# A change to a kernel

A Trainium2 kernel in raw Bass. Each change is traced through the code before it is run; then its result is given, and at the end why.

## The inputs

From the reference program:

~~~python
D_MODEL = 1024
BATCH = 1
SEQ = 256
DEPTH = 1
MLA_HEADS = 8
MLA_NOPE_DIM = 64
MLA_ROPE_DIM = 32
MLA_V_DIM = 64
MLA_Q_RANK = 256
MLA_KV_RANK = 128
MLA_WIDTH = MLA_HEADS * MLA_V_DIM
MOBA_HEADS = 8
MOBA_HEAD_DIM = 64
MOBA_WIDTH = MOBA_HEADS * MOBA_HEAD_DIM
MOBA_BLOCK = 256
MOBA_TOPK = 3
MOBA_Q_CHUNK = 16
ATTN_Q_BLOCK = 128
ROPE_THETA = 10000.0
EPS = 1e-6
N_BRANCHES = 2
IN_SIZES = (MLA_Q_RANK, MLA_KV_RANK, MLA_ROPE_DIM, MLA_WIDTH,
            MOBA_WIDTH, MOBA_WIDTH, MOBA_WIDTH, MOBA_WIDTH, N_BRANCHES * D_MODEL)
D_IN = MLA_Q_RANK + MLA_KV_RANK + MLA_ROPE_DIM + MLA_WIDTH + 4 * MOBA_WIDTH + N_BRANCHES * D_MODEL
DEPTH_2 = 2
N_MIXERS = 2
N_NSA_LAYERS = (DEPTH_2 + 1) // 2
N_DIFF_LAYERS = DEPTH_2 // 2
HEAD_DIM = 64
ROPE_DIM = HEAD_DIM // 4
ROPE_THETA_2 = 500000.0
NSA_HEADS = D_MODEL // HEAD_DIM
NSA_GROUPS = 4
NSA_HPG = NSA_HEADS // NSA_GROUPS
CMP_BLOCK = 32
CMP_STRIDE = 16
CMP_HIDDEN = 2 * HEAD_DIM
SEL_BLOCK = 64
SEL_TOPK = 16
def setup_inputs(seed=0):
    out = dict(first_inputs(seed))
    for name, value in second_inputs(seed + 1).items():
        if name != "x":
            out[name + "_2"] = value
    return out
def setup_inputs(seed=0):
    import zlib
    import numpy as np
    out = dict(_drawn_inputs(seed))
    spreads = {}
    factors = {'b_ada': 4.206,
     'g_post': 3.764,
     'g_q_lat': 8.0,
     'g_kv_lat': 4.502,
     'b_merge': 8.0,
     'ln_mix_g_2': 8.0,
     'ln_mlp_g_2': 2.907,
     'b_ada_2': 2.736,
     'nsa_b_gate_2': 8.0,
     'nsa_q_gain_2': 8.0,
     'nsa_k_gain_2': 8.0,
     'nsa_pe_k_2': 8.0,
     'nsa_pe_v_2': 3.619,
     'diff_q_gain_2': 8.0,
     'diff_k_gain_2': 8.0,
     'diff_lk1_2': 3.637,
     'diff_lq2_2': 8.0,
     'diff_lk2_2': 8.0,
     'diff_subln_g_2': 173.413}
    for name, (base, spread) in spreads.items():
        noise = np.random.default_rng([zlib.crc32(name.encode()), seed]).standard_normal(out[name].shape)
        drawn = base * np.exp(spread * noise) if base else spread * noise
        out[name] = __import__('jax').numpy.asarray(drawn.astype(out[name].dtype))
    for name, factor in factors.items():
        out[name] = (out[name] * factor).astype(out[name].dtype)
    return out
~~~

## The kernel

This version passes the check below. Parts that the changes do not touch are left out, as marked.

~~~python
from contextlib import ExitStack
import math
import numpy as np
import concourse.bass as bass
from concourse import mybir
from concourse.alu_op_type import AluOpType as ALU
ACT = mybir.ActivationFunctionType
AX = mybir.AxisListType
F32 = mybir.dt.float32
F32R = mybir.dt.float32r
I32 = mybir.dt.int32
P = 128
S = 256
M = S // P
D = 1024
# ... lines 16 to 18 left out
RING = 4
SLOT = 2048
PART = 1024
PARTS = 3
# ... lines 23 to 27 left out
DVE_JOBS = ("merge", "w_o_mla", "w_o_moba", "nsa_out", "diff_out", "mlp_out0", "mlp_out1")
class Plan:
    def __init__(self):
        self.chunks = []
        self.jobs = []
        self.parts = []
        self.last_part = []
        self.pair_at = {}
        self.works = {}
# ... lines 37 to 39 left out
        self.turned = {"act": 0, "dve": 0}
        self.turned_after = {}
        self.pt_of_unit = []
        self.copied = {"act": 0, "dve": 0}
        self.copied_after = {}
# ... lines 45 to 50 stand in the diff
    def pair(self, stage, weight, kt, c0, n, lhs="hT", lhs0=0, T=False, key=None):
        spec = dict(stage=stage, lhs=lhs, lhs0=lhs0, n=n, T=T, key=c0 if key is None else key, parts=[])
        for k0 in range(0, kt, 4):
            c = self.chunk(weight, k0, min(4, kt - k0), c0, n)
# ... lines 55 to 61 stand in the diff
        self.pair_at[(stage, spec["key"])] = len(self.last_part) - 1
    def work(self, stage, n, by="both"):
        self.works[stage] = self.n_works
        for i in range(n):
            w = self.n_works + i
            if by == "units":
                self.n_units += 1
                self.work_free.append(("probs_ready", self.n_units))
                continue
            who = ("act", "dve")[w % 2] if by == "both" else by
            self.turned[who] += 1
            self.work_free.append(("turned_" + who, self.turned[who]))
        self.n_works += n
        self.turned_after[stage] = dict(self.turned)
def make_plan():
    p = Plan()
    p.pair("lat", "w_in", DT, 0, 416)
    for i, name in enumerate(("q_mb", "k_mb", "v_mb")):
        p.pair(name, "w_in", DT, 928 + 512 * i, 512, key=0)
    for n0, n in ((0, 512), (512, 256)):
        p.pair("uq", "w_uq", 2, n0, n, lhs="latT")
    for n0 in (0, 512):
        p.pair("ukv", "w_ukv", 1, n0, 512, lhs="latT", lhs0=2)
    for name, c0 in (("z_mla", 416), ("z_mb", 2464)):
        p.pair(name, "w_in", DT, c0, 512, key=0)
    for i in range(4):
        p.pair("merge", "w_in", DT, 2976 + 512 * i, 512, key=512 * i)
    for name, lhs0 in (("w_o_mla", 0), ("w_o_moba", 4)):
        for n0 in (0, 512):
            p.pair(name, name, 4, n0, 512, lhs0=lhs0)
    for n0 in (0, 512):
        p.pair("w_out", "w_out", DT, n0, 512)
    for layer, (first, n_first, mix_out) in enumerate((("nsa_in", 2608, "nsa_out"), ("diff_in", 3072, "diff_out"))):
        for n0 in range(0, n_first, 512):
            p.pair(first, first, DT, n0, min(512, n_first - n0))
        if layer == 0:
            p.cmp_chunk = [p.chunk(w, 0, 16, 0, 128) for w in ("ck1", "cv1")]
        for n0 in (0, 512):
            p.pair(mix_out, mix_out, DT, n0, 512)
        for f in range(8):
            p.pair("mlp_in%d" % layer, "mlp_in%d" % layer, DT, 512 * f, 512, T=True)
        for n0 in (0, 512):
            p.pair("mlp_out%d" % layer, "mlp_out%d" % layer, 32, n0, 512, lhs="hidT")
    for stage, n, by in (
            ("cols", 1, "dve"), ("x0", 4, "act"), ("latT", 2, "dve"), ("mbqT", 2, "both"), ("mbkT", 2, "both"),
            ("mb", 8, "units"), ("mlaT", 8, "both"), ("mla", 8, "units"), ("uT", 4, "dve"), ("yT", 4, "dve"),
            ("x1", 4, "act"), ("cmpin", 4, "dve"), ("hid", 2, "dve"), ("kv_cmp", 2, "dve"), ("kcT", 1, "dve"),
# ... lines 109 to 119 left out
    for job in p.jobs:
        who = job["by"] = "dve" if job["stage"] in DVE_JOBS else "act"
        p.copied[who] += 1
        p.job_free.append(("copied_" + who, p.copied[who]))
# ... lines 124 to 131 stand in the diff
    def spread(pieces, a, b):
        halves = [2 * n + h for n in pieces for h in range(2)]
        for i, h in enumerate(halves):
            p.half_after[h] = a + i * (b - a) // len(halves)
    def first_part(stage, key=0):
# ... lines 137 to 143 stand in the diff
    p.piece_sum = {}
    for n in range(4, 30):
        p.piece_sum.setdefault(p.half_after[2 * n + 1] + 2, []).append(n)
    last_of = {c: q for q, (c, _, _, _) in enumerate(p.parts)}
    after = {}
    for h in range(8, 60):
        taken = p.half_after.get(h - ADA_RING, 0)
        fit = [c for c in sorted(last_of) if c - RING in last_of and last_of[c - RING] <= p.half_after[h] + PARTS]
        late = [c for c in fit if last_of[c - RING] >= taken + PARTS]
        after.setdefault(late[0] if late else max(fit, default=0), []).append(h)
    at, moved = 0, {}
    for h in range(8, 60):
        at = max(at, next(c for c, hs in after.items() if h in hs))
        moved.setdefault(at, []).append(h)
    after = moved
    p.loads = [("ada", h) for h in range(8)]
    for c in range(len(p.chunks)):
        p.loads.append(("w", c))
        p.loads += [("ada", h) for h in after.get(c, [])]
    return p
def build(nc, t_in, out):
    plan = make_plan()
    jobs, works = plan.jobs, plan.works
    with ExitStack() as ctx:
# ... lines 168 to 173 left out
        sem = Named()
        bank = [ctx.enter_context(nc.psum_tensor("bank%d" % i, [P, 512], F32)) for i in range(8)]
        ring = sb("ring", [P, RING, SLOT])
        high = sb("weight_high", [P, PARTS, PART], F32R)
        low = sb("weight_low", [P, PARTS, PART], F32R)
# ... lines 179 to 181 left out
        hT = [sb("hT_" + part, [P, DT, S], F32R) for part in ("high", "low")]
# ... lines 183 to 190 left out
        hidT = [over("hidT_" + part, [P, 32, S], 32 * S * i) for i, part in enumerate(("high", "low"))]
        latT = [over("latT_" + part, [P, 3, S], A_ACT + (18 + 3 * i) * S) for i, part in enumerate(("high", "low"))]
        scrA = sb("scratch_a", [P, M, D])
        gate = sb("gates", [P, 3, D])
# ... lines 195 to 208 left out
        tiny = sb("tiny", [P, 880])
        pos_i = sb("pos_i", [P, 2, M], I32)
# ... lines 211 to 220 left out
        q_gain, k_gain = tiny[:, 0:64], tiny[:, 64:256].rearrange("p (a d) -> p a d", d=64)
        dq_gain, dk_gain, sub_gain = tiny[:, 256:320], tiny[:, 320:384], tiny[:, 384:512]
        b_gate, lqk = tiny[:, 512:560], tiny[:, 560:816].rearrange("p (a d) -> p a d", d=64)
        inv_freq = tiny[:, 816:872]
# ... lines 225 to 227 left out
        lat = act[:, 0:832].rearrange("p (m n) -> p m n", m=M)
# ... lines 229 to 231 left out
        merge = act[:, 2880:6976].rearrange("p (m n) -> p m n", m=M)
        qk_mb = act[:, 6976:9024].rearrange("p (a m n) -> p a m n", a=2, m=M)
        y_rows = act[:, 6976:9024].rearrange("p (m n) -> p m n", m=M)
        v_mb = scrA[:, 1, :].rearrange("p (m h d) -> p m h d", m=M, h=8)
        qT_mb, kT_mb = qk[:, 0:4, :], qk[:, 4:8, :]
        qT_mla, kT_mla = qk[:, 8:16, :], qk[:, 16:24, :]
        b_merge = scrB
# ... lines 239 to 249 left out
        hid = small[:, 0:120].rearrange("p (a n) -> p a n", a=2)
# ... lines 251 to 254 left out
        w_c2 = sb("w_c2", [P, 2, 64])
# ... lines 256 to 268 left out
        def part_words(q):
            c, k, nk, _ = plan.parts[q]
            n = plan.chunks[c][4]
            return ring[:, c % RING, k * n:(k + nk) * n], nk * n
        weights = {k: t_in[k][0].rearrange("(t p) n -> p t n", p=P) for k in
                   ("w_in", "w_uq", "w_ukv", "w_o_mla", "w_o_moba", "w_out", "w_ada")}
        for name, src, i in (("nsa_in", "nsa_w_in_2", 0), ("nsa_out", "nsa_w_out_2", 0), ("diff_in", "diff_w_in_2", 0),
# ... lines 276 to 278 left out
            weights[name] = t_in[src][i].rearrange("(t p) n -> p t n", p=P)
        ada2 = [t_in["w_ada_2"][i].rearrange("(t p) n -> p t n", p=P) for i in range(2)]
# ... lines 281 to 289 left out
        def piece_use(n):
            if n < 6:
                part, half = n // 2, n % 2
                return ("gate", 0, 512 * half) if part == 2 else ("col", 0, part, 4 * half, C_BADA + 4 * n)
            layer, q = (n - 6) // 12, (n - 6) % 12
            part, half = q // 2, q % 2
            if part in (2, 5):
                return "gate", (1 + 2 * layer + part // 5) % 3, 512 * half
# ... lines 298 to 308 left out
        def spread(ap, shape):
            return ap.to_broadcast(shape)
        def turned(eng, stage):
            for who in ("act", "dve"):
                eng.wait_ge(sem["turned_" + who], plan.turned_after[stage][who])
        def copied(eng, stage):
            for who in ("act", "dve"):
                if plan.copied_after[stage][who]:
                    eng.wait_ge(sem["copied_" + who], plan.copied_after[stage][who])
        pair_of = [p for p, q in enumerate(plan.last_part) for _ in range(q - (plan.last_part[p - 1] if p else -1))]
        def stage_parts(stage):
            return [q for q, p in enumerate(pair_of) if jobs[2 * p]["stage"] == stage]
        def beside_parts(name, step):
            parts = {"mb": stage_parts("z_mla") + stage_parts("z_mb"), "mla": stage_parts("merge")}.get(name, [])
            per = -(-len(parts) // 10)
            mine = parts[per * step:per * (step + 1)]
# ... lines 325 to 328 left out
        def _(sp):
            r = 0
            for src in (t_in["c"][0], t_in["c_2"][0], t_in["g_pre"][0], t_in["b_ada"][0, 0:2048],
                        t_in["ln_mix_g_2"].rearrange("a n -> (a n)"), t_in["ln_mlp_g_2"].rearrange("a n -> (a n)"),
                        t_in["g_q_lat"][0], t_in["g_kv_lat"][0]):
                n = src.shape[0] // P
                sp.dma_start(vec_rows[r:r + n, :], src.rearrange("(r n) -> r n", n=P)).then_inc(sem["rows_in"], 16)
                r += n
            for name in ("nsa_pe_k_2", "nsa_pe_v_2"):
                sp.dma_start(vec_rows[r:r + 16, :], t_in[name][0].rearrange("(r a) d -> r (a d)", a=2))\
                    .then_inc(sem["rows_in"], 16)
                r += 16
            for layer in range(2):
                for half_ in range(2):
                    q = 32 * layer + 16 * half_
                    sp.dma_start(vec_rows2[q:q + 16, :], t_in["b_ada_2"][layer, 3072 * half_:3072 * half_ + 2048]
                                .rearrange("(r n) -> r n", n=P)).then_inc(sem["rows_in"], 16)
            for kind, n in plan.loads:
# ... lines 347 to 354 stand in the diff
                    if n == 4:
                        sp.dma_start(x[:, :, :], t_in["x"][0].rearrange("(m p) n -> p m n", p=P))\
                            .then_inc(sem["x_in"], 16)
                    src, c0 = piece_source(n // 2)
                    if n >= ADA_FIRST + ADA_RING:
                        sp.wait_ge(sem["ada_used"], n - ADA_RING + 1)
                    k = 4 * (n % 2)
                    sp.dma_start(ada_slot(n), src[:, k:k + 4, c0:c0 + 512]).then_inc(sem[ada_arrived(n)[0]], 16)
            for m in range(M):
                sp.wait_ge(sem["x_done4"], m + 1)
                sp.dma_start(out[0, m * P:(m + 1) * P, :], x[:, m, :]).then_inc(sem["stored"], 16)
            sp.wait_ge(sem["stored"], 16 * M)
        @block.tensor
        def _(pe):
            def reduce_piece(n):
# ... lines 370 to 373 left out
                if use[0] == "gate":
# ... lines 375 to 380 left out
            def bank_for(j):
                if j >= 3:
                    name, value = plan.job_free[j - 3]
                    pe.wait_ge(sem[name], value)
                return bank[j % 3]
            def run_part(q):
                c, _, nk, k_w = plan.parts[q]
                p = pair_of[q]
# ... lines 389 to 395 stand in the diff
                    j = 2 * p + half
                    b = bank_for(j) if first else bank[j % 3]
                    for k in range(nk):
                        a = job["lhs0"] + k_w + k
                        begin, end = first and k == 0, last and k == nk - 1
                        if job["T"]:
                            for i in range(2):
                                f = (2 * half + i) * P
                                for s_, (w, v) in enumerate(((wh, ah), (wh, al), (wl, ah))):
# ... lines 405 to 407 left out
                        else:
                            t = slice(half * P, (half + 1) * P)
                            for s_, (v, w) in enumerate(((ah, wh), (ah, wl), (al, wh))):
                                mm = pe.matmul(b[:, 0:n], v[:, a, t], w[:, k, :],
                                               start=begin and s_ == 0, stop=end and s_ == 2)
                    if half == 0 and last:
# ... lines 414 to 420 left out
            def work_bank(w):
                if w >= 2:
                    name, value = plan.work_free[w - 2]
                    pe.wait_ge(sem[name], value)
                return bank[4 + w % 2]
            def turn(stage, src, n_tiles, ready=None, per=2, rows=P):
                for i in range(0, n_tiles, per):
                    w = works[stage] + i // per
                    b = work_bank(w)
                    for k in range(i, min(i + per, n_tiles)):
                        for m in range(M):
                            if ready is not None and m + (i > 0) * M < M and k == i:
                                pe.wait_ge(sem[ready], m + 1)
                            s = src(k, m)
                            o = (k - i) * S + m * P
                            mm = pe.transpose(b[0:s.shape[-1], o:o + P], s, ident[:, :])
                    mm.then_inc(sem["work_ready"], 1)
            def scores(name, i, q, kk):
                w = works[name] + i
                b = work_bank(w)
                pe.matmul(b[:, 0:P], q[:, 0:P], kk[:, 0:P], start=True, stop=True)
                pe.matmul(b[:, P:384], q[:, P:S], kk[:, 0:S], start=True, stop=True).then_inc(sem["work_ready"], 1)
# ... lines 443 to 482 left out
            pe.transpose(bank[4][:, 128:192], vec_rows2[:, :], ident[0:64, 0:64]).then_inc(sem["work_ready"], 1)
# ... lines 484 to 512 left out
            for a in range(2):
                pe.wait_ge(sem["u_ready"], a + 1)
                for i in range(2):
# ... lines 516 to 521 left out
                    mm.then_inc(sem["work_ready"], 1)
# ... lines 523 to 532 left out
            for a in range(2):
                pe.wait_ge(sem["kv_doubled"], 1)
                for i in range(2):
# ... lines 536 to 541 left out
                    mm.then_inc(sem["work_ready"], 1)
            for a in range(2):
                pe.wait_ge(sem["turned_dve"], plan.work_free[works["cmpin"] + 2 * a + 1][1])
                c = plan.cmp_chunk[a]
                pe.wait_ge(sem["chunk_in%d" % (c % RING)], 16 * (c // RING + 1))
# ... lines 547 to 553 left out
                mm.then_inc(sem["work_ready"], 1)
            pe.wait_ge(sem["turned_dve"], plan.work_free[works["hid"]][1])
            pe.wait_ge(sem["w_c2_in"], 32)
            b = work_bank(works["kv_cmp"])
            pe.matmul(b[0:60, 0:64], hid[:, 0, :], w_c2[:, 0, :], start=True, stop=True).then_inc(sem["work_ready"], 1)
# ... lines 559 to 563 left out
            mm.then_inc(sem["work_ready"], 1)
            pe.wait_ge(sem["k_cmp_ready"], 1)
            b = work_bank(works["kcT"])
            pe.transpose(b[:, 0:60], k_cmp2[0:60].rearrange("p a d -> p (a d)"), ident[0:60, 0:60])\
                .then_inc(sem["work_ready"], 1)
# ... lines 569 to 572 left out
            for m in range(M):
                for odd in range(2):
# ... lines 575 to 579 left out
                    mm.then_inc(sem["work_ready"], 1)
            for m in range(M):
# ... lines 582 to 585 left out
                mm.then_inc(sem["work_ready"], 1)
            for m in range(M):
                pe.wait_ge(sem["turned_act"], plan.work_free[works["cmpT"] + m][1])
                pe.wait_ge(sem["turned_dve"], plan.work_free[works["kv_cmp"] + 1][1])
                for f in range(2):
                    b = work_bank(works["cmpO"] + 2 * m + f)
                    pe.matmul(b[:, :], pcT[0:120, m, f, :], blockV[0:120, f].rearrange("p h d -> p (h d)"),
                              start=True, stop=True).then_inc(sem["work_ready"], 1)
# ... lines 594 to 630 left out
        def _(act_e):
# ... lines 632 to 634 left out
            def turn_out(stage, i, put):
                w = works[stage] + i
                if w % 2 == 0:
                    e.wait_ge(sem["work_ready"], w + 1)
# ... lines 639 to 644 left out
            def high_out(stage, i, dst, scale=1.0):
                w = works[stage] + i
                e.wait_ge(sem["work_ready"], w + 1)
# ... lines 648 to 657 left out
            def split_high(q):
# ... lines 659 to 661 left out
                e.wait_ge(sem["chunk_in%d" % (c % RING)], 16 * (c // RING + 1))
                if q >= PARTS:
                    e.wait_ge(sem["part_done"], q - PARTS + 1)
                src, n = part_words(q)
                e.activation(high[:, q % PARTS, 0:n], src, ACT.Copy).then_inc(sem["high_ready"], 1)
# ... lines 667 to 672 left out
            def follow_stage(stage):
                for q in stage_parts(stage):
                    follow(q)
            def norm_stage(i, ready):
# ... lines 677 to 685 left out
                for t in range(4):
                    w = works["x%d" % i] + t
                    e.wait_ge(sem["work_ready"], w + 1)
# ... lines 689 to 697 left out
            def take_job(j):
                job = jobs[j]
                if job["by"] != "act":
                    return
                name, value = plan.job_done[j]
                e.wait_ge(sem[name], value)
                b, m, c0, stage = bank[j % 3], job["half"], job["c0"], job["stage"]
                n = job.get("n")
                if stage == "lat":
                    ins = e.activation(lat[:, m, :], b[:, 0:416], ACT.Copy)
                elif stage in ("q_mb", "k_mb"):
                    ins = e.activation(qk_mb[:, int(stage == "k_mb"), m, :], b[:, :], ACT.Copy,
                                       scale=HEAD_SCALE if stage == "q_mb" else 1.0)
                elif stage == "v_mb":
                    ins = e.activation(v_mb[:, m, :, :].rearrange("p h d -> p (h d)"), b[:, :], ACT.Copy)
                elif stage == "uq":
                    ins = e.activation(q_up[:, m, c0:c0 + n], b[:, 0:n], ACT.Copy, scale=MLA_SCALE)
                elif stage == "ukv":
                    h0 = c0 // P
                    src = b[:, :].rearrange("p (h d) -> p h d", d=P)
                    dst = k_up[:, m, :].rearrange("p (h d) -> p h d", d=96)
                    e.activation(dst[:, h0:h0 + 4, 0:64], src[:, :, 0:64], ACT.Copy)
                    ins = e.activation(v_mla[:, m, h0:h0 + 4, :], src[:, :, 64:128], ACT.Copy)
                elif stage in ("z_mla", "z_mb"):
                    ins = e.activation(z[stage][:, m, :], b[:, :], ACT.Copy)
                elif stage == "w_out":
                    ins = e.activation(scrA[:, m, c0:c0 + n], b[:, 0:n], ACT.Copy)
                elif stage == "nsa_in":
                    ins = e.activation(nsa[:, m, c0:c0 + n], b[:, 0:n], ACT.Copy)
                elif stage == "diff_in":
# ... lines 728 to 739 left out
            def exps(name, i):
                u, w = plan.unit0[name] + i, works[name] + i
# ... lines 742 to 749 left out
            def attention(name, heads, comps=1):
                for i in range(heads + 2):
# ... lines 752 to 759 left out
                        e.wait_ge(sem["pt_ready"], t + 1)
                        if t >= 2:
                            e.wait_ge(sem["o_ready"], t - 1)
                        e.activation(probsT[:, t % 2, :], bank[6][:, 0:384], ACT.Copy).then_inc(sem["pt_taken"], 1)
# ... lines 764 to 776 stand in the diff
                e.activation(scrA[:, 0, 512 * m:512 * m + 256], lat[:, m, 0:256], ACT.Square, accum_out=ss[:, c:c + 1])\
                    .then_inc(sem["ss_lat"], 1)
                e.activation(scrA[:, 0, 512 * m + 256:512 * m + 384], lat[:, m, 256:384], ACT.Square, accum_out=ss[:, c + 2:c + 3])\
                    .then_inc(sem["ss_lat"], 1)
            follow_stage("q_mb")
            e.wait_ge(sem["angles"], 1)
            e.activation(cs[:, :, :, :], trig[:, :, :, :], ACT.Sin).then_inc(sem["cos_sin"], 1)
# ... lines 784 to 790 stand in the diff
            follow_stage("ukv")
            for name, dst in (("mbqT", qT_mb), ("mbkT", kT_mb)):
                for i in range(2):
                    turn_out(name, i, plain(dst))
            attention("mb", 8)
# ... lines 796 to 798 left out
            copied(e, "merge")
# ... lines 800 to 802 left out
            e.activation(merge[:, :, :].rearrange("p m n -> p (m n)"), merge[:, :, :].rearrange("p m n -> p (m n)"),
                         ACT.Sigmoid).then_inc(sem["merge_sig"], 1)
            high_tiles("uT")
            follow_stage("w_o_mla")
            follow_stage("w_o_moba")
            high_tiles("yT")
            follow_stage("w_out")
            copied(e, "w_out")
# ... lines 811 to 815 left out
            follow_stage("nsa_in")
            copied(e, "nsa_in")
            for m in range(M):
                e.activation(scrA[:, m, :], nsa[:, m, 0:D], ACT.Square).then_inc(sem["nsa_sq"], 1)
                src = nsa[:, m, 1536:2560].rearrange("p (a n) -> p a n", a=2)[:, :, 0:256]
                e.activation(act[:, 7264 + 512 * m:7776 + 512 * m].rearrange("p (a n) -> p a n", a=2), src,
# ... lines 822 to 824 left out
            for a in range(2):
                e.wait_ge(sem["work_ready"], works["hid"] + a + 1)
                if a:
                    e.wait_ge(sem["turned_dve"], plan.work_free[works["hid"]][1])
                e.activation(stat[:, 64:124], bank[4 + (works["hid"] + a) % 2][:, 0:60], ACT.Sigmoid)\
# ... lines 830 to 835 left out
            for m in range(M):
                w = works["cmpT"] + m
                e.wait_ge(sem["work_ready"], w + 1)
# ... lines 839 to 847 left out
            follow_stage("nsa_out")
            norm_stage(2, "x_done1")
            follow_stage("mlp_in0")
            follow_stage("mlp_out0")
            norm_stage(3, "x_done2")
            follow_stage("diff_in")
            copied(e, "diff_in")
# ... lines 855 to 857 left out
            for name, dst in (("dqT", dqT), ("dkT", dkT)):
                for i in range(4):
                    turn_out(name, i, plain(dst))
# ... lines 861 to 865 left out
            follow_stage("diff_out")
            norm_stage(4, "x_done3")
            follow_stage("mlp_in1")
            follow_stage("mlp_out1")
        @block.gpsimd
        def _(pool):
            e = pool
            chain = Chain(e, "pool_chain")
            chain(e.memset(ident[:, :], 0.0))
# ... lines 875 to 890 stand in the diff
                                  pattern=[[-1, P]], channel_multiplier=1))
            for buf, inside, outside in ((cmp_neg, 0.0, NEG), (cmp_keep, 1.0, 0.0)):
                chain(e.memset(buf[:, :, :], inside))
                chain(e.affine_select(out=buf[:, :, :], in_=buf[:, :, :], compare_op=ALU.is_ge, fill=outside,
                                      base=-31, pattern=[[P, M], [-16, 15]], channel_multiplier=1))
            chain(e.memset(own[:, :], 1.0))
            chain(e.affine_select(out=own[:, :], in_=own[:, :], compare_op=ALU.is_ge, fill=0.0, base=0,
                                  pattern=[[-15, 8]], channel_multiplier=1))
# ... lines 899 to 904 stand in the diff
                    chain(e.tensor_scalar(rstd[0:p, c:c + n], ss[0:p, c:c + n], 1.0 / elements, EPS, ALU.mult, ALU.add))
                for g, (c, n, _) in enumerate(groups):
# ... lines 907 to 921 stand in the diff
                for i in range(16 * layer, 16 * layer + 16):
                    f = 2 * (i % 16)
                    e.wait_ge(sem["hidden_high"], i + 1)
                    v = whole[:, i % 3, :]
                    chain(e.tensor_tensor(v, v, v, ALU.mult))
                    e.tensor_tensor(hidT[1][:, f:f + 2, :].rearrange("p a s -> p (a s)"), v,
                                    hidT[0][:, f:f + 2, :].bitcast(F32).rearrange("p a s -> p (a s)"), ALU.subtract)\
# ... lines 929 to 939 stand in the diff
            chain = Chain(e, "dve_chain")
            flat = lambda ap: ap
            e.wait_ge(sem["work_ready"], 1)
            e.tensor_copy(cols[:, 0:107], bank[4][:, 0:107])
# ... lines 944 to 947 left out
            def half_piece(h):
                n, c = h // 2, (0 if h < 12 else 8)
                name, value = ada_arrived(h)
                e.wait_ge(sem[name], value)
# ... lines 952 to 966 left out
            def piece_end(n):
# ... lines 968 to 973 left out
                else:
                    g = 0 if n < 6 else 1 + (n - 6) // 12 * 2 + ((n - 6) % 12) // 6
                    e.wait_ge(sem["gate_in%d" % g], 16)
                    dst = gate[:, use[1], use[2]:use[2] + 512]
                    e.tensor_tensor(dst, bank[3][:, :], dst, ALU.add).then_inc(sem["mod_taken"], 1)
                if n == 5:
                    e.wait_ge(sem["mod_taken"], 6)
                    e.wait_ge(sem["g_post_in"], 16)
                    e.tensor_tensor(gate[:, 0, :], gate[:, 0, :], gate[:, 2, :], ALU.mult).then_inc(sem["gg_ready"], 1)
            def turn_out(stage, i, put):
                w = works[stage] + i
                if w % 2 == 1:
                    e.wait_ge(sem["work_ready"], w + 1)
                    put(i, bank[5]).then_inc(sem["turned_dve"], 1)
            def plain(dst, rows=P):
                def put(i, b):
                    return e.tensor_copy(dst[0:rows, 2 * i:2 * i + 2, :].rearrange("p a s -> p (a s)"), b[0:rows, :])
# ... lines 991 to 999 left out
            def norm_stage(i):
# ... lines 1001 to 1006 left out
                if i == 0:
                    for q in range(PARTS):
                        split_low(q)
                for t in range(4):
                    w = works["x%d" % i] + t
# ... lines 1012 to 1014 left out
                    e.tensor_tensor(hT[1][:, 2 * t:2 * t + 2, :].rearrange("p a s -> p (a s)"), whole[:, t % 3, :],
                                    hT[0][:, 2 * t:2 * t + 2, :].bitcast(F32).rearrange("p a s -> p (a s)"),
                                    ALU.subtract).then_inc(sem["x_split"], 1)
            turned_low = [0]
            def low_out(stage, i, lows, highs, scale=None):
                w = works[stage] + i
# ... lines 1021 to 1023 left out
                for k, (lo, hi) in enumerate(zip(lows, highs)):
                    n = 512 if scale is None else S
                    src = b[:, k * n:(k + 1) * n]
                    if scale is None:
                        ins = e.tensor_tensor(lo, src, hi, ALU.subtract)
                    else:
                        ins = e.scalar_tensor_tensor(out=lo, in0=src, scalar=scale[:, k:k + 1], in1=hi, op0=ALU.mult,
                                                     op1=ALU.subtract)
                ins.then_inc(sem["turned_dve"], 1)
            def low_tiles(stage):
                for i in range(4):
                    flat2 = "p a s -> p (a s)"
# ... lines 1036 to 1047 stand in the diff
                    take_job(2 * p)
                    take_job(2 * p + 1)
                split_low(q + PARTS)
                for h, at in plan.half_after.items():
                    if at == q:
# ... lines 1053 to 1055 left out
            def follow_stage(stage):
                for q in stage_parts(stage):
                    follow(q)
            def rope(x1, x2, c, s, o1, o2, tmp):
# ... lines 1060 to 1063 left out
                e.tensor_tensor(o1, tmp[0], tmp[1], ALU.subtract)
# ... lines 1065 to 1067 left out
            def take_job(j):
                job = jobs[j]
                if job["by"] == "dve":
                    b, m, c0, stage = bank[j % 3], job["half"], job["c0"], job["stage"]
                    name, value = plan.job_done[j]
                    e.wait_ge(sem[name], value)
                    t = scrB[:, D + (j % 2) * 512:D + (j % 2) * 512 + 512]
                    if stage == "merge":
                        e.wait_ge(sem["b_merge_in"], 16)
                        e.tensor_tensor(merge[:, m, c0:c0 + 512], b[:, :], b_merge[:, c0:c0 + 512], ALU.add)\
                            .then_inc(sem["copied_dve"], 1)
                    elif stage == "w_o_mla":
                        e.wait_ge(sem["merge_sig"], 1)
                        e.tensor_tensor(y_rows[:, m, c0:c0 + 512], b[:, :], merge[:, m, c0:c0 + 512], ALU.mult)\
                            .then_inc(sem["copied_dve"], 1)
                    elif stage == "w_o_moba":
                        e.tensor_tensor(t, b[:, :], merge[:, m, D + c0:D + c0 + 512], ALU.mult)\
# ... lines 1085 to 1088 left out
                    else:
                        k = {"nsa_out": 1, "mlp_out0": 2, "diff_out": 3, "mlp_out1": 4}[stage]
                        g = gate[:, k % 3, c0:c0 + 512]
# ... lines 1092 to 1097 left out
            def maxima(name, i):
                u, w = plan.unit0[name] + i, works[name] + i
                b = bank[4 + w % 2]
                e.wait_ge(sem["work_ready"], w + 1)
# ... lines 1102 to 1107 left out
            def outputs(name, i):
# ... lines 1109 to 1124 left out
                if name in ("mb", "mla"):
                    dst = o_blk[:, int(name == "mb"), :, 64 * i:64 * i + 64]
                    e.tensor_tensor(dst, o, w, ALU.mult).then_inc(sem["o_taken"], 1)
                else:
# ... lines 1129 to 1131 left out
                    dst = scrA[:, :, 64 * i:64 * i + 64]
# ... lines 1133 to 1179 left out
            e.wait_ge(sem["tiny_in"], 16 * 13)
# ... lines 1181 to 1273 left out
            for m in range(M):
                gl = nsa[:, m, 2560:2608]
                e.tensor_tensor(gl, gl, b_gate, ALU.add).then_inc(sem["gl_biased"], 1)
# ... lines 1277 to 1284 left out
            for i in range(4):
                w = works["cmpin"] + i
                a, g0 = i // 2, 2 * (i % 2)
                e.wait_ge(sem["work_ready"], w + 1)
                for half_ in range(2):
                    lo = 64 * half_
                    src = bank[4 + w % 2][lo:lo + 64, :].rearrange("p (g i t c) -> p g i t c", g=2, i=16, c=2)[:, :, :, :, half_]
# ... lines 1292 to 1310 left out
            for f in range(2):
                src = hid[:, 1, 30 * f:30 * f + 30].rearrange("p (g c) -> p g c", g=2)
# ... lines 1313 to 1315 left out
            e.wait_ge(sem["work_ready"], w + 1)
# ... lines 1317 to 1322 left out
            e.wait_ge(sem["work_ready"], w + 1)
            for f in range(2):
                src = bank[4 + w % 2][0:120, 64 * f:64 * f + 64].unsqueeze(1).to_broadcast([120, 8, 64])
# ... lines 1326 to 1339 left out
            e.wait_ge(sem["work_ready"], w + 1)
# ... lines 1341 to 1345 left out
            for m in range(M):
                p3 = pc[:, m, :].rearrange("p (h c) -> p h c", c=15)
                for odd in range(2):
                    w = works["cmpS"] + 2 * m + odd
                    e.wait_ge(sem["work_ready"], w + 1)
# ... lines 1351 to 1386 left out
            for m in range(M):
                for f in range(2):
                    w = works["cmpO"] + 2 * m + f
                    e.wait_ge(sem["work_ready"], w + 1)
# ... lines 1391 to 1408 left out
            for m in range(M):
                for a in range(2):
                    e.wait_ge(sem["diff_sq"], 2 * m + a + 1)
                    src = scrA[:, m, :] if a == 0 else scrB[:, m * D:(m + 1) * D]
# ... lines 1413 to 1454 left out
def kernel(**inputs):
# ... lines 1456 to 1463 left out
    t_in = {name: nc.dram_tensor("in_" + name, a.shape, mybir.dt.from_np(a.dtype), kind="ExternalInput").ap()
# ... lines 1465 to 1469 left out
~~~

## The check

Each version is built for the chip and then run in the instruction-level simulator with its race detector on. The run must end, and the outputs must be finite and agree with the reference within bounds. A version can fail by a data race, a semaphore race, a deadlock, NaN or inf, wrong values, a read of memory that it has not written, or a refusal by the build. The simulator fills memory that was never written with NaN and refuses most reads of bytes that still belong to an earlier tile. The race detector takes semaphore waits and drains, with what follows from them, as order. Queue order serves between TensorE's matmuls and transposes, except in the row-tile case below; on another engine it does not order a compute instruction's write after an earlier compute instruction's read, whatever the distance. It also counts as data races, when nothing orders them, two engines on one PSUM bank and 32-partition quadrant, reads included; two matmuls from different row tiles of one tiling mode into one bank and quadrant; and two Pool instructions in which different Q7 cores both read or both write the same 16 partitions, the cores being counted from each operand's start partition. A wait on an engine's compute instruction covers its earlier compute instructions. Most reads of SBUF or PSUM bytes last written under another tensor's name are refused, padding included.

## Change 1, to the kernel above

~~~diff
--- before.py
+++ after.py
@@ -45,6 +45,7 @@
         self.job_free = []
         self.job_done = []
         self.chunk_free = {}
+        self.low_by, self.low_count = [], []
     def chunk(self, weight, k0, kt, c0, n):
         self.chunks.append((weight, k0, kt, c0, n))
         return len(self.chunks) - 1
@@ -55,7 +56,6 @@
             for k in range(0, min(4, kt - k0), 2):
                 spec["parts"].append(len(self.parts))
                 self.parts.append((c, k, min(2, min(4, kt - k0) - k), k0 + k))
-            self.chunk_free[c] = ("low_ready", len(self.parts))
         self.last_part.append(len(self.parts) - 1)
         for half in range(2):
             self.jobs.append(dict(spec, half=half, m=half, c0=spec["key"]))
@@ -124,8 +124,16 @@
         p.copied_after[job["stage"]] = dict(p.copied)
     for j in range(len(p.jobs)):
         p.job_done.append(("first_done", j // 2 + 1) if j % 2 == 0 else ("part_done", p.last_part[j // 2] + 1))
+    n_low = {"dve": 0, "pool": 0}
+    for q, (c, k, nk, k_w) in enumerate(p.parts):
+        stage = next(p.jobs[2 * i]["stage"] for i, last in enumerate(p.last_part) if q <= last)
+        who = "pool" if q % 2 and not stage.startswith("mlp_in") else "dve"
+        n_low[who] += 1
+        p.low_by.append(who)
+        p.low_count.append(n_low[who])
+        p.chunk_free.setdefault(c, {})["low_ready_" + who] = n_low[who]
     for a in range(2):
-        p.chunk_free[p.cmp_chunk[a]] = ("work_ready", p.works["hid"] + a + 1)
+        p.chunk_free[p.cmp_chunk[a]] = {"work_ready": p.works["hid"] + a + 1}
     p.pieces = [("w_ada", 0, 512 * i) for i in range(6)]
     for layer in range(2):
         p.pieces += [("w_ada_2", layer, 512 * i) for i in range(12)]
@@ -137,7 +145,7 @@
         q = p.pair_at[(stage, key)]
         return p.last_part[q - 1] + 1 if q else 0
     p.half_after = {}
-    spread(range(4, 14), 0, first_part("w_out"))
+    spread(range(4, 14), 5, first_part("w_out"))
     spread(range(14, 18), first_part("nsa_in"), first_part("nsa_out") - 4)
     spread(range(18, 26), first_part("mlp_in0"), first_part("diff_in") - 4)
     spread(range(26, 30), first_part("diff_in"), first_part("diff_out") - 4)
@@ -347,8 +355,8 @@
                 if kind == "w":
                     w, k0, kt, c0, cn = plan.chunks[n]
                     if n >= RING:
-                        name, value = plan.chunk_free[n - RING]
-                        sp.wait_ge(sem[name], value)
+                        for name, value in plan.chunk_free[n - RING].items():
+                            sp.wait_ge(sem[name], value)
                     sp.dma_start(slot(n), weights[w][:, k0:k0 + kt, c0:c0 + cn]).then_inc(
                         sem["chunk_in%d" % (n % RING)], 16)
                 else:
@@ -389,7 +397,7 @@
                 first, last = q == 0 or pair_of[q - 1] != p, q == plan.last_part[p]
                 job = jobs[2 * p]
                 n = job["n"]
-                pe.wait_ge(sem["low_ready"], q + 1)
+                pe.wait_ge(sem["low_ready_" + plan.low_by[q]], plan.low_count[q])
                 wh, wl = [buf[:, q % PARTS, 0:nk * n].rearrange("p (k n) -> p k n", k=nk) for buf in (high, low)]
                 ah, al = operand[job["lhs"]]
                 for half in range(2):
@@ -764,13 +772,9 @@
                     for q in two:
                         follow(q)
             norm_stage(0, "x_in")
+            follow_stage("lat")
             e.dma_start(gate[:, 2, :], t_in["g_post"][0].partition_broadcast(P)).then_inc(sem["g_post_in"], 16)
             e.dma_start(gate[:, 0, :], t_in["b_ada"][0, 2048:3072].partition_broadcast(P)).then_inc(sem["gate_in0"], 16)
-            e.dma_start(gate[:, 1, :], t_in["b_ada_2"][0, 2048:3072].partition_broadcast(P)).then_inc(sem["gate_in1"], 16)
-            e.dma_start(b_merge[:, :], t_in["b_merge"][0].partition_broadcast(P)).then_inc(sem["b_merge_in"], 16)
-            for a, name in enumerate(("nsa_w_ck2_2", "nsa_w_cv2_2")):
-                e.dma_start(w_c2[:, a, :], t_in[name][0]).then_inc(sem["w_c2_in"], 16)
-            follow_stage("lat")
             copied(e, "lat")
             for m in range(M):
                 c = SS["lat"] + m
@@ -784,7 +788,11 @@
             e.wait_ge(sem["lam_sums"], 1)
             e.activation(lam[:, 2:4], lam[:, 0:2], ACT.Exp).then_inc(sem["lam_exp"], 1)
             follow_stage("k_mb")
+            e.dma_start(b_merge[:, :], t_in["b_merge"][0].partition_broadcast(P)).then_inc(sem["b_merge_in"], 16)
             follow_stage("v_mb")
+            e.dma_start(gate[:, 1, :], t_in["b_ada_2"][0, 2048:3072].partition_broadcast(P)).then_inc(sem["gate_in1"], 16)
+            for a, name in enumerate(("nsa_w_ck2_2", "nsa_w_cv2_2")):
+                e.dma_start(w_c2[:, a, :], t_in[name][0]).then_inc(sem["w_c2_in"], 16)
             high_out("latT", 0, [latT[0][:, k, :] for k in range(2)], cols[:, C_GQ:C_GQ + 2])
             high_out("latT", 1, [latT[0][:, 2, :]], cols[:, C_GKV:C_GKV + 1])
             follow_stage("uq")
@@ -875,16 +883,6 @@
             chain(e.affine_select(out=ident[:, :], in_=ident[:, :], compare_op=ALU.not_equal, fill=1.0, base=0,
                                   pattern=[[-1, P]], channel_multiplier=1))
             e.memset(ones[:, :], 1.0).then_inc(sem["const_ready"], 1)
-            for o, name in enumerate(("positions", "positions_2")):
-                e.dma_start(pos_i[:, o, :], t_in[name][0].rearrange("(m p) -> p m", p=P),
-                            allow_slow_non_contiguous=True).then_inc(sem["tiny_in"], 16)
-            for dst, src in ((q_gain, t_in["nsa_q_gain_2"][0]), (tiny[:, 64:256], t_in["nsa_k_gain_2"].rearrange("l a d -> (l a d)")),
-                             (dq_gain, t_in["diff_q_gain_2"][0]), (dk_gain, t_in["diff_k_gain_2"][0]),
-                             (sub_gain, t_in["diff_subln_g_2"][0]), (b_gate, t_in["nsa_b_gate_2"][0]),
-                             (lqk[:, 0, :], t_in["diff_lq1_2"][0]), (lqk[:, 1, :], t_in["diff_lk1_2"][0]),
-                             (lqk[:, 2, :], t_in["diff_lq2_2"][0]), (lqk[:, 3, :], t_in["diff_lk2_2"][0]),
-                             (inv_freq, t_in["inv_freq"])):
-                e.dma_start(dst, src.partition_broadcast(P)).then_inc(sem["tiny_in"], 16)
             chain(e.memset(half_neg[:, :], -0.5))
             chain(e.memset(causal[:, :], 0.0))
             chain(e.affine_select(out=causal[:, :], in_=causal[:, :], compare_op=ALU.is_ge, fill=NEG, base=0,
@@ -899,6 +897,16 @@
             chain(e.affine_select(out=own[:, :], in_=own[:, :], compare_op=ALU.is_ge, fill=0.0, base=14,
                                   pattern=[[15, 8]], channel_multiplier=-1))
             e.memset(stat[:, 127:128], 0.0).then_inc(sem["masks_ready"], 1)
+            def split_low(q):
+                if q < len(plan.parts) and plan.low_by[q] == "pool":
+                    e.wait_ge(sem["high_ready"], q + 1)
+                    src, n = part_words(q)
+                    e.tensor_tensor(low[:, q % PARTS, 0:n], src, high[:, q % PARTS, 0:n].bitcast(F32), ALU.subtract)\
+                        .then_inc(sem["low_ready_pool"], 1)
+            def follow_stage(*stages):
+                for q in range(len(plan.parts)):
+                    if jobs[2 * pair_of[q]]["stage"] in stages:
+                        split_low(q + PARTS)
             def root(name, groups, count, p=P):
                 e.wait_ge(sem["ss_" + name], count)
                 for c, n, elements in groups:
@@ -907,15 +915,32 @@
                     e.tensor_tensor(rstd[0:p, c:c + n], rstd[0:p, c:c + n], half_neg[0:p, 0:n], ALU.pow)\
                         .then_inc(sem["rs_" + name], 1)
             root("x0", [(SS["x0"], 2, D)], 2)
+            for o, name in enumerate(("positions", "positions_2")):
+                e.dma_start(pos_i[:, o, :], t_in[name][0].rearrange("(m p) -> p m", p=P),
+                            allow_slow_non_contiguous=True).then_inc(sem["tiny_in"], 16)
+            for dst, src in ((q_gain, t_in["nsa_q_gain_2"][0]), (tiny[:, 64:256], t_in["nsa_k_gain_2"].rearrange("l a d -> (l a d)")),
+                             (dq_gain, t_in["diff_q_gain_2"][0]), (dk_gain, t_in["diff_k_gain_2"][0]),
+                             (sub_gain, t_in["diff_subln_g_2"][0]), (b_gate, t_in["nsa_b_gate_2"][0]),
+                             (lqk[:, 0, :], t_in["diff_lq1_2"][0]), (lqk[:, 1, :], t_in["diff_lk1_2"][0]),
+                             (lqk[:, 2, :], t_in["diff_lq2_2"][0]), (lqk[:, 3, :], t_in["diff_lk2_2"][0]),
+                             (inv_freq, t_in["inv_freq"])):
+                e.dma_start(dst, src.partition_broadcast(P)).then_inc(sem["tiny_in"], 16)
+            for q in range(PARTS):
+                split_low(q)
+            follow_stage("lat")
             root("lat", [(SS["lat"], 2, 256), (SS["lat"] + 2, 2, 128)], 4)
+            follow_stage("q_mb", "k_mb", "v_mb", "uq", "ukv", "z_mla", "z_mb", "merge")
             e.wait_ge(sem["gg_ready"], 1)
             e.dma_start(gate[:, 2, :], t_in["b_ada_2"][0, 5120:6144].partition_broadcast(P)).then_inc(sem["gate_in2"], 16)
+            follow_stage("w_o_mla", "w_o_moba", "w_out")
             root("y", [(SS["y"], 2, D)], 2)
             e.wait_ge(sem["x_done0"], 2)
             e.dma_start(gate[:, 0, :], t_in["b_ada_2"][1, 2048:3072].partition_broadcast(P)).then_inc(sem["gate_in3"], 16)
             root("x1", [(SS["x1"], 2, D)], 2)
+            follow_stage("nsa_in")
             root("nsa", [(SS["nsa"], 48, 64)], 4)
             root("kc", [(SS["kc"], 1, 64)], 1, 60)
+            follow_stage("nsa_out")
             e.wait_ge(sem["x_done1"], 2)
             e.dma_start(gate[:, 1, :], t_in["b_ada_2"][1, 5120:6144].partition_broadcast(P)).then_inc(sem["gate_in4"], 16)
             def square_hidden(layer):
@@ -929,11 +954,15 @@
                         .then_inc(sem["hidden"], 1)
             root("x2", [(SS["x2"], 2, D)], 2)
             square_hidden(0)
+            follow_stage("mlp_in0", "mlp_out0")
             root("x3", [(SS["x3"], 2, D)], 2)
+            follow_stage("diff_in")
             root("diff", [(SS["diff"], 64, 64)], 4)
             root("sub", [(SS["sub"], 16, P)], 2)
+            follow_stage("diff_out")
             root("x4", [(SS["x4"], 2, D)], 2)
             square_hidden(1)
+            follow_stage("mlp_in1", "mlp_out1")
         @block.vector
         def _(dve):
             e = dve
@@ -1036,12 +1065,12 @@
                     low_out(stage, i, [hT[1][:, 2 * i:2 * i + 2, :].rearrange(flat2)],
                             [hT[0][:, 2 * i:2 * i + 2, :].bitcast(F32).rearrange(flat2)])
             def split_low(q):
-                if q >= len(plan.parts):
+                if q >= len(plan.parts) or plan.low_by[q] != "dve":
                     return
                 e.wait_ge(sem["high_ready"], q + 1)
                 src, n = part_words(q)
                 e.tensor_tensor(low[:, q % PARTS, 0:n], src, high[:, q % PARTS, 0:n].bitcast(F32), ALU.subtract)\
-                    .then_inc(sem["low_ready"], 1)
+                    .then_inc(sem["low_ready_dve"], 1)
             def follow(q):
                 p = pair_of[q]
                 if q == plan.last_part[p]:
~~~

### Trace

1. Hunks in order.
- Plan init: new lists `low_by`, `low_count`.
- `pair`: drops the single `chunk_free` entry.
- `make_plan`: odd parts outside `mlp_in*` go to "pool", others to "dve"; per-engine counts; `chunk_free` becomes a dict; cmp chunks likewise.
- `spread(range(4, 14), 5, ...)` instead of 0.
- SP: loops over the dict's waits.
- PE: waits on `low_ready_dve` or `low_ready_pool`.
- ACT, two hunks: DMAs of g_post and gate 0 move behind `follow_stage("lat")`; b_merge behind k_mb; gate 1 and w_c2 behind v_mb.
- Pool: the 13 tiny DMAs move behind `root("x0")`; new `split_low` and `follow_stage`, interleaved with the roots.
- DVE: `split_low` skips Pool parts and increments `low_ready_dve`.

2. Part numbers. A pair with kt=8 has 4 parts. lat is 0-3, q/k/v_mb 4-15, uq 16-17, ukv 18-19, z 20-27, merge 28-43, w_o_mla 44-47, w_o_moba 48-51, w_out 52-59, nsa_in 60-83, nsa_out 84-91, mlp_in0 92-123, mlp_out0 124-155, diff_in 156-179, diff_out 180-187, mlp_in1 188-219, mlp_out1 220-251.

3. Does every Pool part get split exactly once? Pool runs q=0..2 (only 1), then `split_low(q + PARTS)` for each stage named. The list lat; q_mb to merge; w_o and w_out; nsa_in; nsa_out; mlp; diff_in; diff_out; mlp covers all stages in ascending order, so 3, 5, 7 and on to 251, with parts 93-123 and 189-219 skipped. `if q < len(plan.parts)` bounds the tail. The counts match `low_count`.

4. Is the reuse of `low[:, q % PARTS]` ordered? Slot 0 is written by DVE for part 0, then by Pool for part 3. PE reads part 0 after `low_ready_dve` 1. ACT's `split_high(3)` waits `part_done` 1, and Pool waits `high_ready` 4. That chain orders both the earlier write and PE's read before Pool's write. Middle trip: part 45 waits `high_ready` 46, which follows `part_done` 43, hence part 42. Closed by `e.wait_ge(sem["part_done"], q - PARTS + 1)`.

5. Does PE still see `high` ready? Either splitter waits `high_ready` at q+1 before its increment, so the one low wait carries ACT's write too.

6. Ring reuse. Chunk 0 holds parts 0 (DVE) and 1 (Pool): its dict is dve 1, pool 1. Chunk 4 waits both. ACT's reads of parts 0 and 1 precede each splitter's `high_ready` wait, so the DMA follows all three readers. uq chunks have one part each (16 DVE, 17 Pool) and a single wait suffices. The cmp chunks keep `work_ready`. Each low semaphore has one incrementing engine, so no other increment can meet a wait.

7. Operand legality. Pool's `tensor_tensor` reads `ring` and `high` and writes `low`, all SBUF; the Trainium skill's PSUM page forbids Pool only PSUM. The passing `square_hidden` already subtracts into an F32R tensor from a bitcast F32 operand on Pool. All operands start at partition 0 over 128 partitions, so core k touches its own 16 partitions only.

8. Can Pool's in-order stream lock at the start? `root("x0")` needs two `ss_x0` counts from ACT's `norm_stage(0, "x_in")`; x is loaded before the first weight chunk. Then the tiny DMAs go out without a wait, ahead of any split. DVE's `wait_ge(sem["tiny_in"], 16 * 13)` therefore depends only on the x0 statistics; ACT's lines inside norm_stage are left out. Part 1 waits Pool, which has passed the root by then. Parts 3 and 5 are split before `root("lat")`; 5 needs `high_ready` 6, given by ACT's follow of part 2. `root("lat")` needs all of lat, parts 0-3, already supplied.

9. The moved gate DMAs. Half 8 now follows part 5; half 9 is at 5+47//20=7, so piece 4 is summed at 9. Piece 5 has halves at 9 and 12 and is summed at 14. ACT issues gate 0 and g_post after following parts 0-3, whose highs reach 6 and need part 3 done. DVE meets `gate_in0` only past part 5, and ACT's lat work does not depend on that. Start 5 keeps halves 8 and 9 behind the lat stage.

10. gate 1 and b_merge. Piece 10's second half is index 13: 5+13*47//20=35, while ACT issues gate 1 after part 15. `b_merge_in` is waited at merge, part 28 on; the DMA goes after part 11. `w_c2_in` is waited in the NSA stage. The destinations are the same as before and every reader keeps its wait.

11. Gate 2's reload. Pool now waits `gg_ready` after following merge, having split up to 45. `gg_ready` comes near part 14 from DVE, so it does not need Pool beyond. `gate_in2` is needed for pieces 16 and 17, in nsa_in, and Pool's reload is issued before it splits 47. The g_post row has been consumed by the `gg_ready` multiply.

12. Stage boundaries. Following w_out reaches 61, whose high needs part 58, not `root("y")`. Then root y, `x_done0` and root x1 come in dependency order, and 63 is split afterwards, when nsa_in runs. Following nsa_in reaches 85; its chunk waits parts 82 and 83, and Pool splits 83 before 85. The cmp chunks stand between, with frees from DVE/PE work that needs no later Pool split. Following nsa_out yields 87, 89, 91 before `x_done1`.

13. Could `square_hidden(0)` block a needed split? It waits `hidden_high` 16, all of mlp_in0. Parts 92-123 are DVE-only, so they finish without Pool splits. Part 125 is first needed in mlp_out0. A half falls at 92+8*60//16=122; if DVE waited there on an ada load queued behind low 125, part 123 (low issued in DVE's follow of 120) would still run and let Pool reach 125. No cycle. The second layer has the same shape: 219 ends the DVE run, 221 follows.

14. SP's ada placement. For half 8, `half_after`=5 allows chunks with `last_of[c-RING]` at most 8, and the first late one is c=5, which waits lows 2 and 3. Both precede DVE's half at part 5. The assignment stays monotone through `moved`. ADA_RING's value is left out, but the rule bounds the waited part by `half_after + PARTS`, and steps 11-13 show Pool reaching such parts unaided.

15. Forecast. The riskiest new access is Pool's write of `low` in a slot DVE wrote last and PE read; `e.wait_ge(sem["high_ready"], q + 1)` behind ACT's `part_done` wait closes it. The riskiest order, Pool's roots between splits, shows no cycle in the printed lines. A pass is expected; the remaining doubt is a deadlock through waits in left-out lines.

Verdict before the run: it passes the check (chance of passing: 83 in 100).

### Result

The version passed the check.

## Why change 1 passed

A near version deadlocked:

~~~text
DeadlockException: Deadlock detected!
simulate(): machine quiescent with 36 timeline(s) still parked — deadlock:
  core 0 I-6166: parked on SemWait { wait: SyncWait { sync_type: semaphore, id: 128, ant_name: Some("first_done"), wait_mode: sem_ge_imm, wait_value: Some(2), wait_reg: None }, receive_overhead_ns: 8 }
  core 0 I-676: parked on SemWait { wait: SyncWait { sync_type: semaphore, id: 115, ant_name: Some("low_ready_pool"), wait_mode: sem_ge_imm, wait_value: Some(4), wait_reg: None }, receive_overhead_ns: 29 }
  core 0 I-7815: parked on SemWait { wait: SyncWait { sync_type: semaphore, id: 198, ant_name: Some("gg_ready"), wait_mode: sem_ge_imm, 
~~~

From that version to this one:

~~~diff
--- before.py
+++ after.py
@@ -930,7 +930,8 @@
             follow_stage("lat")
             root("lat", [(SS["lat"], 2, 256), (SS["lat"] + 2, 2, 128)], 4)
+            follow_stage("q_mb", "k_mb", "v_mb", "uq", "ukv", "z_mla", "z_mb", "merge")
             e.wait_ge(sem["gg_ready"], 1)
             e.dma_start(gate[:, 2, :], t_in["b_ada_2"][0, 5120:6144].partition_broadcast(P)).then_inc(sem["gate_in2"], 16)
-            follow_stage("q_mb", "k_mb", "v_mb", "uq", "ukv", "z_mla", "z_mb", "merge", "w_o_mla", "w_o_moba", "w_out")
+            follow_stage("w_o_mla", "w_o_moba", "w_out")
             root("y", [(SS["y"], 2, D)], 2)
             e.wait_ge(sem["x_done0"], 2)
~~~

The most breakable place is Pool's in-order stream around `e.wait_ge(sem["gg_ready"], 1)`. Pool now supplies odd lows, and PE waits for them at `sem["low_ready_" + plan.low_by[q]]`. `gg_ready` comes only from DVE's end of piece 5. Its halves sit at parts 9 and 12 and its sum is keyed to part 14, so it needs Pool's lows 7, 9, 11 and 13 first.

`follow_stage("q_mb", ..., "merge")` ahead of the wait keeps it right: Pool has split through part 45 before it parks. Gate 2's reload still goes out before part 47, and pieces 16 and 17 use it only in the nsa_in stage.

The near version had that wait directly after `root("lat", ...)`. Pool had then split 1, 3 and 5, a count of 3. The message shows waits on `low_ready_pool` 4 (part 7), `first_done` 2 (the first half of q_mb's pair, parts 4 to 7, which ends in part 7) and `gg_ready`: most likely PE, a consumer of q_mb, and Pool, a cycle.

The deciding rule comes from the code: an engine may not wait, ahead of work it owes, for an event that needs that work. The message confirms it.

The trace in hindsight. Step 11 decided it: `gg_ready` comes near part 14, and Pool waits only after splitting 45.

One step is false. Step 12, "its chunk waits parts 82 and 83": two cmp chunks stand between nsa_in and nsa_out, so with `RING = 4` the chunk of parts 84 and 85 waits for parts 80 and 81. The conclusion is unharmed, since Pool splits 81 before 85.

Steps 8 and 9 relied on the left-out body of ACT's `follow`. Step 14 left ADA_RING unknown. The pass settles, for the simulated run, the doubt about a deadlock through left-out waits; it settles nothing about the chip.

To carry over. When part of a producer's work moves to another in-order engine, check each wait already in that engine's stream: the event awaited must not need work that the engine issues only after the wait.
